# A change to a kernel

A Trainium2 kernel in Tile. Each change is traced through the code before it is run; then its result is given, and at the end why.

## The inputs

From the reference program:

~~~python
D_MODEL = 1024
BATCH = 1
SEQ = 1024
DEPTH = 2
N_MIXERS = 2
N_A_LAYERS = (DEPTH + 1) // 2
N_B_LAYERS = DEPTH // 2
HGRN_EXPAND = 128
HGRN_HEADS = D_MODEL // HGRN_EXPAND
HGRN_HEAD_K = HGRN_EXPAND
HGRN_HEAD_V = D_MODEL // HGRN_HEADS
HGRN_CHUNK = 32
CONV_WIDTH = 31
D_FF = 4 * D_MODEL
DEEPNORM_ALPHA = (2.0 * DEPTH) ** 0.25
DEEPNORM_BETA = (8.0 * DEPTH) ** -0.25
LN_EPS = 1e-5
RMS_EPS = 1e-6
GATE_EPS = 1e-6
kernel_name = "hgrn2_conformer_interleaved_deepnorm"
_drawn_inputs = setup_inputs
def setup_inputs(seed: int = 0) -> dict:
    key = jax.random.key(seed)
    ks = jax.random.split(key, 20)
    D, F, K = D_MODEL, D_FF, CONV_WIDTH
    beta = DEEPNORM_BETA
    def nrm(k, shape, scale):
        return jax.random.normal(k, shape, jnp.float32) * scale
    x = nrm(ks[0], (BATCH, SEQ, D), 1.0)
    ln_mix_g = 1.0 + nrm(ks[1], (DEPTH, D), 0.02)
    ln_mix_b = nrm(ks[2], (DEPTH, D), 0.02)
    ln_ffn_g = 1.0 + nrm(ks[3], (DEPTH, D), 0.02)
    ln_ffn_b = nrm(ks[4], (DEPTH, D), 0.02)
    ffn_w1 = nrm(ks[5], (DEPTH, D, F), D ** -0.5 * beta)
    ffn_w2 = nrm(ks[6], (DEPTH, F, D), F ** -0.5 * beta)
    col_scale = jnp.concatenate([jnp.ones((2 * D,), jnp.float32), jnp.full((D,), beta, jnp.float32),
                                 jnp.ones((D,), jnp.float32)])
    a_w_in = nrm(ks[7], (N_A_LAYERS, D, 4 * D), D ** -0.5) * col_scale
    a_lb_logits = nrm(ks[8], (N_A_LAYERS, D), 0.5)
    a_norm_g = 1.0 + nrm(ks[9], (N_A_LAYERS, D), 0.02)
    a_w_out = nrm(ks[10], (N_A_LAYERS, D, D), D ** -0.5 * beta)
    b_w_pw1 = nrm(ks[11], (N_B_LAYERS, D, 2 * D), D ** -0.5)
    b_b_pw1 = nrm(ks[12], (N_B_LAYERS, 2 * D), 0.02)
    b_w_dw = nrm(ks[13], (N_B_LAYERS, K, D), K ** -0.5)
    b_b_dw = nrm(ks[14], (N_B_LAYERS, D), 0.02)
    b_ln_g = 1.0 + nrm(ks[15], (N_B_LAYERS, D), 0.02)
    b_ln_b = nrm(ks[16], (N_B_LAYERS, D), 0.02)
    b_w_pw2 = nrm(ks[17], (N_B_LAYERS, D, D), D ** -0.5 * beta)
    b_b_pw2 = nrm(ks[18], (N_B_LAYERS, D), 0.02)
    return {"x": x, "ln_mix_g": ln_mix_g, "ln_mix_b": ln_mix_b, "ln_ffn_g": ln_ffn_g, "ln_ffn_b": ln_ffn_b,
            "ffn_w1": ffn_w1, "ffn_w2": ffn_w2,
            "a_w_in": a_w_in, "a_lb_logits": a_lb_logits, "a_norm_g": a_norm_g, "a_w_out": a_w_out,
            "b_w_pw1": b_w_pw1, "b_b_pw1": b_b_pw1, "b_w_dw": b_w_dw, "b_b_dw": b_b_dw,
            "b_ln_g": b_ln_g, "b_ln_b": b_ln_b, "b_w_pw2": b_w_pw2, "b_b_pw2": b_b_pw2}
def setup_inputs(seed=0):
    import zlib
    import numpy as np
    out = dict(_drawn_inputs(seed))
    spreads = {}
    factors = {'a_norm_g': 8.0,
     'b_b_pw1': 8.0,
     'b_b_dw': 7.133,
     'b_ln_g': 8.0,
     'b_ln_b': 8.0,
     'b_b_pw2': 4.16}
    for name, (base, spread) in spreads.items():
        noise = np.random.default_rng([zlib.crc32(name.encode()), seed]).standard_normal(out[name].shape)
        drawn = base * np.exp(spread * noise) if base else spread * noise
        out[name] = __import__('jax').numpy.asarray(drawn.astype(out[name].dtype))
    for name, factor in factors.items():
        out[name] = (out[name] * factor).astype(out[name].dtype)
    return out
~~~

## The kernel

This version passes the check below. Parts that the changes do not touch are left out, as marked.

~~~python
from contextlib import ExitStack
from math import prod
import concourse.bass as bass
import concourse.tile as tile
from concourse import mybir
from concourse.masks import make_identity
F32 = mybir.dt.float32
F32R = mybir.dt.float32r
I32 = mybir.dt.int32
AF = mybir.ActivationFunctionType
ALU = mybir.AluOpType
PSUM = bass.MemoryType.PSUM
P = 128
D = 1024
S = 1024
KB = D // P
H = 8
HT = 512
NTB = HT // P
TAPS = 31
PAD = TAPS - 1
NFC = 8
ALPHA = 4.0 ** 0.25
LN_EPS = 1e-5
RMS_EPS = 1e-6
GATE_EPS = 1e-6
QSCALE = 2.0**-30
NRM, LB, BPW1, BDW, CLG, CLB, TAP = 0, 8, 16, 32, 40, 48, 56
NPAR = TAP + KB * TAPS
KBYTES = 220
PAIRS = [("q", 0), ("q", 1), ("q", 2), ("q", 3), ("g", 0), ("q", 4), ("q", 5), ("q", 6), ("g", 1), ("q", 7), ("g", 2), ("g", 3)]
NPOOL = 12
SEQ = "P00 P01 P02 P03 P04 P05 P06 P07 P10 P11 P12 P13 N0 P14 F0 P15 S0 P16 P17 UA0 UA1 UA2 UA3 UA4 N1 UA5 F1 UA6 S1 UA7 UB0 UB1 UB2 UB3 UB4 UB5 UB6 UB7"
ORDER = (1, 2, 6, 5, 7, 3, 4)
class Ring:
    def __init__(self, views):
        self.views, self.at = list(views), 0
    def __call__(self):
        self.at += 1
        return self.views[(self.at - 1) % len(self.views)]
class Slots:
    def __init__(self, nc, vector, slots, raws=None, spare=None, rate=0, when=()):
        self.nc, self.vector, self.slots, self.raws = nc, vector, slots, raws
        self.queue, self.todo, self.behind = [], [], []
        self.spare, self.rate, self.when, self.made = spare, rate, when, 0
    def plan(self, aps):
        self.todo.extend(aps)
    def split(self, slot, raw, c=slice(None)):
        self.nc.scalar.copy(out=slot[:, 0, c], in_=raw[:, c])
        self.vector.tensor_tensor(out=slot[:, 1, c], in0=raw[:, c], in1=slot[:, 0, c].bitcast(F32), op=ALU.subtract)
    def load(self, pieces=1):
        src, slot = self.todo.pop(0), self.slots()
# ... lines 53 to 68 left out
    def count(self, slot):
        if self.spare:
            self.made += 1
            if self.made in self.when and self.made * self.rate // 8 > (self.made - 1) * self.rate // 8:
                self.spare(slot[:, 1, :1].bitcast(F32))
    def ahead(self, n):
        while self.todo and len(self.queue) < n:
            for _ in self.load():
                pass
    def take(self, n=1):
        self.ahead(n)
        got, self.queue = self.queue[:n], self.queue[n:]
        return got
class Forms(Slots):
    def __init__(self, nc, vector, slots, raws, sums, spare=None, rate=0, when=()):
        super().__init__(nc, vector, slots, raws, spare, rate, when)
        self.sums = sums
    def form(self, raw):
        slot = self.slots()
        self.split(slot, raw)
        self.queue.append(slot)
        self.count(slot)
    def add(self, x, y, out=None):
        out = self.sums() if out is None else out
        self.vector.tensor_tensor(out=out, in0=x, in1=y, op=ALU.add)
        return out
# ... lines 95 to 115 left out
    def ahead(self, n):
        while self.todo and len(self.queue) < n:
            units = self.todo[0]
            if isinstance(units[0], tuple):
                units = self.todo[0] = [self.unit(*u) for u in units]
            if all([next(u, units) is None for u in units]):
                continue
            self.todo.pop(0)
class Clocked:
    def __init__(self, engine, clock, cost):
        self.engine, self.clock, self.cost = engine, clock, cost
    def __getattr__(self, name):
        op = getattr(self.engine, name)
        def timed(*args, **kw):
            self.clock[0] += self.cost(name, args, kw)
            return op(*args, **kw)
        return timed
WAIT = object()
class Background:
    def __init__(self):
        self.jobs, self.pooled, self.chores = [], [], []
        self.pe, self.dve, self.pool, self.margin, self.hold = [0.0], [0.0], [0.0], 0.0, False
    def pump(self):
        now = self.pe[0] - self.margin
        while True:
            busy = False
            for jobs, clock in ((self.pooled, self.pool), (self.jobs, self.dve)):
                if jobs and clock[0] < now and not (self.hold and clock is self.pool):
                    busy |= self.step(jobs)
            if not busy:
                break
        for clock in (self.pool, self.dve):
            clock[0] = max(clock[0], now)
    @staticmethod
    def step(jobs):
        at = next(jobs[0], jobs)
        if at is jobs:
            jobs.pop(0)
        return at is not WAIT
    def flush(self, job):
        for jobs in (self.pooled, self.jobs):
            while job in jobs:
                self.step(jobs)
    def chore(self):
        if self.chores:
            self.chores.pop(0)()
    def done(self):
        while self.chores:
            self.chore()
def columns(ap):
    return prod(ap.shape[1:])
def vector_cost(name, args, kw):
    return 0.13 + columns(kw["out"] if "out" in kw else args[0]) / 900 if name != "bn_stats" else 0.65
def pool_cost(name, args, kw):
    return 0.1 + columns(kw["out"] if "out" in kw else args[0]) / 410
def tensor_cost(name, args, kw):
    return 0.013 + columns(args[0]) / 2390 if name == "matmul" else 0.112
def body(ctx, tc, d, out):
    nc = tc.nc
    cst = ctx.enter_context(tc.tile_pool(name="cst", bufs=1))
    stat = ctx.enter_context(tc.tile_pool(name="stat", bufs=4))
    dram = ctx.enter_context(tc.tile_pool(name="dram", bufs=1, space=bass.MemoryType.DRAM))
    space = ctx.enter_context(tc.tile_pool(name="space", bufs=1)).ring(KBYTES * 1024)
    banks = ctx.enter_context(tc.tile_pool(name="ps", bufs=1, space=PSUM)).tile([P, 8, HT], F32, name="ps")
    edge = [0]
    def view(kb, shape, dt=F32, name="t"):
        at, top = int(kb * 1024), KBYTES * 1024
        if at < edge[0]:
            if edge[0] < top:
                space.tile([P, (top - edge[0]) // 4], F32, name="gap")
            edge[0] = 0
        if at > edge[0]:
            space.tile([P, (at - edge[0]) // 4], F32, name="gap")
        edge[0] = at + (prod(shape) + 7) // 8 * 32
        return space.tile([P, *shape], dt, name=name)
    def ring(kbs, shape, name, dt=F32):
        return Ring([view(kb, shape, dt, name) for kb in kbs])
    def run(kb, n, size):
        return [kb + i * size for i in range(n)]
    def slots(kbs, name):
        return ring(kbs, (2, 1024), name, F32R)
    def raws(kbs, name="raw"):
        return ring(kbs, (1024,), name)
    def bank(ids):
        return Ring([banks[:, i] for i in ids])
    class Room:
        def __init__(self, parts, want):
            self.rings = {}
            parts = [list(p) for p in parts]
            for name, (shape, n, *dt) in sorted(want.items(), key=lambda w: -prod(w[1][0])):
                kb, at = (prod(shape) + 7) // 8 / 32, []
                for _ in range(n):
                    part = next(p for p in parts if p[1] - p[0] >= kb)
                    at.append(part[0])
                    part[0] += kb
                self.rings[name] = ring(at, shape, name, *dt)
        def __call__(self, name):
            return self.rings[name]()
# ... lines 214 to 218 left out
    def acc():
        return rings["mm"]()
    def aux():
        return rings["aux"]().rearrange("p (a b) -> p a b", a=NTB)
    def product(ps, parts, start=True):
        n = len(parts)
        for i, ((lh, ll), (rh, rl)) in enumerate(parts):
            tensor.matmul(ps, lh, rh, start=start and i == 0, stop=False, skip_group_check=not start)
            tensor.matmul(ps, lh, rl, start=False, stop=False, skip_group_check=not start)
            tensor.matmul(ps, ll, rh, start=False, stop=i == n - 1, skip_group_check=not start)
        bg.chore()
        bg.pump()
    def products(pss, lists):
        n = len(lists[0])
        for i in range(n):
            for ps, parts in zip(pss, lists):
                (lh, ll), (rh, rl) = parts[i]
                tensor.matmul(ps, lh, rh, start=i == 0, stop=False)
                tensor.matmul(ps, lh, rl, start=False, stop=False)
                tensor.matmul(ps, ll, rh, start=False, stop=i == n - 1)
    def two(t, *rest):
        return t[(slice(None), 0) + rest], t[(slice(None), 1) + rest]
    def narrow(w, xt):
        return [(two(w, slice(k * P, (k + 1) * P)), two(xt, k)) for k in range(KB)]
    def wide(xt, t, ws):
        return [(two(xt, k, slice(t * P, (t + 1) * P)), two(ws[k // 2], slice((k % 2) * HT, (k % 2 + 1) * HT))) for k in range(KB)]
    def half_x(kb, name):
        return view(kb, (2, KB, HT), F32R, name)
    order = ExitStack()
    order.enter_context(tc.manual_schedule(engines={getattr(mybir.EngineType, e) for e in ("PE", "Pool", "SP", "DVE", "Activation")}))
    par = cst.tile([P, NPAR], F32, name="par")
    ident = cst.tile([P, P], F32, name="ident")
    wide_t, rows = (HT,), (NTB, P)
    XF, VS, VO = {}, {}, {}
    x00, x10, x01, x11, t6 = [view(kb, (4, HT), F32, "xr") for kb in run(112, 5, 8)]
    a0, a1, a2, a3, s5 = [view(kb, (2, 1024), F32, "vr") for kb in run(152, 5, 8)]
    vd = [[dram.tile([P, NTB, HT], F32, name=f"vd{m}{n}") for n in range(2)] for m in range(2)]
    ticks, waiting = [0], []
    def later(n, job):
        if n:
            waiting.append((ticks[0] + n, job))
        else:
            job()
    def tick(n=1):
        for _ in range(n):
            ticks[0] += 1
            for at, job in [w for w in waiting if w[0] <= ticks[0]]:
                waiting.remove((at, job))
                job()
    sums = {}
    def block_sums(name, layer, c, after=None, gap=0):
        t = sums[name, layer, c] = dram.tile([4, P, 1024], F32, name=f"sum_{name}{layer}{c}")
        v, w = t.rearrange("a p n -> p a n"), d[name][layer, c].rearrange("a p n -> p a n")
        queue = nc.sync if after is not None else nc.gpsimd
        if after is not None:
            nc.sync.dma_start(out=t[0:4:2, 0, 0:1], in_=after)
        queue.dma_start(out=v[:, 0:2], in_=w[:, 0:4:2])
        later(gap // 2, lambda: queue.dma_start(out=v[:, 2:4], in_=w[:, 0:2]))
        parts = [lambda: nc.gpsimd.dma_start(out=v[:, 0:2], in_=w[:, 2:4], accum_op=ALU.add)]
        for i in (2, 3):
            parts.append(lambda i=i: nc.gpsimd.dma_start(out=v[:, i], in_=v[:, i - 1], accum_op=ALU.add, max_dma_last_dim=4096))
        for i, part in enumerate(parts):
            later((i + 1) * gap, part)
    to_sum = [(*of, c) for of in (("w2", 0), ("w2", 1)) for c in range(NFC)]
    def form(name, layer, c, i):
        w, t = d[name][layer, c], sums[name, layer, c]
        return {1: w[0], 2: w[1], 6: t[2], 5: t[1], 7: t[0], 3: t[3], 4: w[3]}[i]
    def cut(hi, lo, raw):
        nc.scalar.copy(out=hi, in_=raw)
        vector.tensor_tensor(out=lo, in0=raw, in1=hi.bitcast(F32), op=ALU.subtract)
    def form_x(i):
        XF[i] = view({1: 0, 2: 16, 6: 32, 5: 48, 7: 64, 3: 80, 4: 96}[i], (2, 4, HT), F32R, f"xf{i}")
    def form_v(i):
        at = {1: (80, 88), 2: (96, 104), 5: (192, 200), 6: (208, 80), 7: (192, 200), 3: (208, 184), 4: (192, 200)}[i]
        VS[i] = [view(kb, (2, 1024), F32R, "vw") for kb in at]
    def outs_v(i):
        VO[i] = [view({1: 64, 6: 144, 5: 112, 4: 136}[i] + 2 * t, wide_t, F32, "vo") for t in range(NTB)]
    def cut_x(i, raw, ks=range(4)):
        if i not in XF:
            form_x(i)
        for k in ks:
            cut(XF[i][:, 0, k], XF[i][:, 1, k], raw[:, k])
    def cut_v(i, raw):
        form_v(i)
        for j in range(2):
            cut(VS[i][j][:, 0], VS[i][j][:, 1], raw[:, j])
    def load_x(raw, n, k0):
        for k in (0, 2):
            nc.sync.dma_start(out=raw[:, k : k + 2], in_=d["xT"][n, :, k0 + k : k0 + k + 2, :])
    def load_v(raw, m, i0):
        for j in range(2):
            nc.sync.dma_start(out=raw[:, j], in_=d["wv"][2 * m + i0 // 2, j])
    def v_form(i):
        return [[(two(XF[i], k, slice(t * P, (t + 1) * P)), two(VS[i][k // 2], slice((k % 2) * HT, (k % 2 + 1) * HT))) for k in range(4)] for t in range(NTB)]
    def v_out(i, t):
        ps = banks[:, 4 + t] if i in (2, 5, 3) else banks[:, t]
        o = VO[{1: 1, 2: 1, 6: 6, 3: 6, 5: 5, 7: 5, 4: 4}[i]][t]
        if i in (1, 6, 5):
            nc.scalar.copy(out=o, in_=ps)
            return
        if i == 4:
            nc.scalar.activation(o, ps, AF.Copy, scale=-1.0)
        elif i == 7:
            vector.scalar_tensor_tensor(out=o, in0=o, scalar=-1.0, in1=ps, op0=ALU.mult, op1=ALU.subtract)
# ... lines 323 to 325 left out
        nc.sync.dma_start(out=vd[m][n][:, t, :], in_=o)
    def v_products(i, jobs=()):
        for t, parts in enumerate(v_form(i)):
            product(banks[:, 4 + t] if i in (2, 5, 3) else banks[:, t], parts, i in (1, 2, 5))
            v_out(i, t)
            if t < len(jobs):
                jobs[t]()
            tick(4)
    for k in range(4):
        nc.sync.dma_start(out=x00[:, k], in_=d["xT"][0, :, k, :])
        nc.sync.dma_start(out=a0[:, k // 2, (k % 2) * HT : (k % 2 + 1) * HT], in_=d["wv"][0, k // 2, :, (k % 2) * HT : (k % 2 + 1) * HT])
    load_x(x10, 0, 4)
    load_v(a1, 0, 2)
    form_x(1)
# ... lines 340 to 350 left out
    nc.sync.dma_start(out=par, in_=d["par"])
    make_identity(nc, ident)
    nhalf = cst.tile([P, 8], F32, name="nhalf")
    nc.gpsimd.memset(nhalf, -0.5)
    qs = cst.tile([P, 1], F32, name="qs")
    nc.gpsimd.memset(qs, QSCALE)
    def power_m_half(dst, src, n):
        nc.gpsimd.tensor_tensor(out=dst, in0=src, in1=nhalf[:, :n], op=ALU.pow)
    def add_v(out, x, y):
        for j in range(2):
            vector.tensor_tensor(out=out[:, j], in0=x[:, j], in1=y[:, j], op=ALU.add)
    def diff(out, x, y, ks):
        for k in ks:
            vector.tensor_tensor(out=out[:, k], in0=x[:, k], in1=y[:, k], op=ALU.subtract)
    def minus(out, x, y, ks):
        for k in ks:
            vector.scalar_tensor_tensor(out=out[:, k], in0=x[:, k], scalar=-1.0, in1=y[:, k], op0=ALU.mult, op1=ALU.subtract)
    cut_x(2, x10)
    cut_v(2, a1)
    diff(x00, x00, x01, (0,))
    for k in range(4):
        if k < 3:
            diff(x00, x00, x01, (k + 1,))
        cut_x(5, x00, (k,))
    add_v(s5, a2, a3)
    for t in range(NTB):
        v_out(1, t)
    cut_v(5, s5)
    def x6(*ks):
        minus(t6, x00, x11, ks)
        cut_x(6, t6, ks)
    def x7(*ks):
        diff(x01, x11, x01, ks)
        cut_x(7, x01, ks)
    def x4(*ks):
        minus(x10, t6, x10, ks)
        cut_x(4, x10, ks)
    v_products(2, [lambda: x6(0, 1), lambda: x6(2, 3), lambda: add_v(s5, s5, a0), lambda: cut_v(6, s5)])
    outs_v(5)
    lg = par[:, LB : LB + H]
    sm = cst.tile([P, 4, H], F32, name="sm")
    lb, oml, nrm = cst.tile([P, H], F32, name="lb"), cst.tile([P, H], F32, name="oml"), cst.tile([P, H], F32, name="nrm")
    def bounds():
        vector.tensor_tensor(out=sm[:, 0], in0=lg, in1=lg, op=ALU.subtract)
        nc.scalar.activation(sm[:, 1], sm[:, 0], AF.Exp)
        vector.reciprocal(sm[:, 2], sm[:, 1])
        vector.tensor_tensor(out=sm[:, 3], in0=sm[:, 1], in1=sm[:, 2], op=ALU.mult)
        vector.tensor_tensor(out=lb, in0=sm[:, 3], in1=sm[:, 3], op=ALU.subtract)
        vector.tensor_scalar(out=oml, in0=lb, scalar1=-1.0, scalar2=1.0, op0=ALU.mult, op1=ALU.add)
        vector.tensor_scalar(out=nrm, in0=par[:, NRM : NRM + H], scalar1=1.0 / QSCALE, scalar2=None, op0=ALU.mult)
    v_products(5, [lambda: x7(0, 1), lambda: x7(2, 3), lambda: add_v(a2, a2, a0), lambda: add_v(a1, a1, s5)])
    cut_v(7, a2)
    x4(0, 1, 2, 3)
    outs_v(6)
    v_products(6, [bounds])
    v_products(7, [lambda: cut_x(3, x11, (0, 1)), lambda: cut_x(3, x11, (2, 3)), lambda: cut_v(3, a1)])
    outs_v(4)
    od = [[dram.tile([P, HT], F32, name=f"od{h}{n}") for n in range(2)] for h in range(H)]
    zd = [dram.tile([P, H, HT], F32, name=f"zd{n}") for n in range(2)]
    fs = ring((152, 156, 128, 132), (2, HT), "fs", F32R)
    free = [view(kb, wide_t, F32, "pr") for kb in run(112, 5, 2)]
    total = view(122, wide_t, F32, "total")
    made, blocks_of, at_block, at_form = [], {}, [0], [0]
    def load_block():
        p, b = divmod(at_block[0], 4)
        if p < len(PAIRS) and free:
            at_block[0] += 1
            raw = blocks_of[p, b] = free.pop(0)
            nc.sync.dma_start(out=raw, in_=d["wp"][p, b])
    def make_form(wait=1):
        p, i = divmod(at_form[0], 7)
        if p == len(PAIRS):
            return
        at_form[0] += 1
        i, b, s = ORDER[i], [blocks_of.get((p, k)) for k in range(4)], fs()
        hi, lo = s[:, 0], s[:, 1]
        made.append(s)
        def plus(out, x, y):
            vector.tensor_tensor(out=out, in0=x, in1=y, op=ALU.add)
# ... lines 430 to 435 left out
        def low():
            vector.tensor_tensor(out=lo, in0=raw, in1=hi.bitcast(F32), op=ALU.subtract)
            if i == 2:
                plus(b[0], b[0], b[2])
            if i in (5, 7, 3, 4):
                free.append(raw)
                load_block()
        def high():
            nc.scalar.copy(out=hi, in_=raw)
            later(wait, low)
        later(wait if i in (6, 5) else 0, high)
    level_ps, out_ps = (banks[:, k : k + 2].rearrange("p k (a b) -> p (k a) b", b=P) for k in (3, 5))
    state_ps = banks[:, 7].rearrange("p (a b) -> p a b", b=P)
    qk, gates, vts = {}, {}, {}
    def mul(o, a, b):
        vector.tensor_tensor(out=o, in0=a, in1=b, op=ALU.mult)
    def cutout(t, at, dims):
        return bass.AP(tensor=t.tensor, offset=t.offset + at, ap=[t.ap[0], *dims])
    def load_values(i, at=None):
        h, half = divmod(i, 2)
        vts[i] = vs() if at is None else at
        nc.sync.dma_start(out=vts[i], in_=vd[h // 4][half][:, :, h % 4 * P : (h % 4 + 1) * P])
    def recurrence(h):
        B = qk[h]
        Q, K = B[:, 0], B[:, 1]
        n2 = 2 * HT
        F, T = p1("f"), p1("T")
        totals = {1: F}
        at = 0
        for n in (2, 4, 8, 16, 32, 64, 128):
            totals[n] = T[:, at : at + n2 // n]
            at += n2 // n
        def total(n):
            t = totals[n].rearrange("p (b s) -> p s b", s=2)
            mul(totals[2 * n], t[:, 0], t[:, 1])
        def scale(n):
            nb = n2 // (2 * n)
            o = cutout(Q, n, [[n2 - n, 2], [2 * n, nb], [1, n]])
            mul(o, o, cutout(totals[n], 0, [[1, 2], [2, nb], [0, n]]))
        def levels(a, b):
            for s in range(0, n2, P):
                tensor.matmul(level_ps[:, s // P, :], a[:, s : s + P], b[:, s : s + P], start=True, stop=True)
        def put(i):
            vector.copy_predicated(A, mask[:, i : i + 1, :].to_broadcast([P, 2 * NTB, P]).bitcast(I32), level_ps)
        vector.tensor_scalar(out=F, in0=K, scalar1=GATE_EPS, scalar2=None, op0=ALU.max)
        mul(Q, Q, F)
        total(1)
        later(1, lambda: nc.scalar.activation(K, K, AF.Identity, bias=qs, scale=-QSCALE))
        yield
        scale(1)
        yield
        total(2)
        scale(2)
        yield
        rt, kd = p1("rt"), p1("kd")
        total(4)
        vector.reciprocal(rt, totals[4])
        yield
        other, mine = [[n2 - 4, 2], [8, P], [1, 4]], [[n2 + 4, 2], [8, P], [1, 4]]
        nc.scalar.copy(out=cutout(kd, 4, other), in_=cutout(B, 4, other))
        mul(cutout(kd, 0, mine), cutout(B, 0, mine), cutout(rt, 0, [[1, 2], [2, P], [0, 4]]))
        yield
        scale(4)
        total(8)
        yield
        levels(K, Q)
        total(16)
        later(1, lambda: (scale(8), put(1)))
        yield
        levels(kd[:, 1], kd[:, 0])
        total(32)
        later(1, lambda: put(0))
        yield
        if h == H - 1:
            load_values(2 * h, F[:, :HT].rearrange("p (a b) -> p a b", a=NTB))
        levels(K, Q)
        total(64)
        later(1, lambda: scale(16))
        yield
        for n in (32, 64):
            for s in range(0, n2, 2 * n):
                c, r = divmod(s, P)
                tensor.matmul(level_ps[r : r + n, c, r + n : r + 2 * n], K[:, s : s + n], Q[:, s + n : s + 2 * n], start=True, stop=True)
            if n == 32:
                later(1, lambda: scale(32))
                yield
        dec = p1("dec")
        later(1, lambda: (scale(64), put(2), vector.tensor_copy(out=dec, in_=totals[P])))
        yield
        nk = 2 * NTB - 1
        for c in range(nk):
            tensor.transpose(level_ps[:, c, :], K[:, c * P : (c + 1) * P], ident)
        kt = p1("kt")
        later(1, lambda: nc.scalar.copy(out=kt[:, :nk], in_=level_ps[:, :nk]))
        if h == H - 1:
            load_values(2 * h + 1, F[:, HT:].rearrange("p (a b) -> p a b", a=NTB))
        yield
        o, on = F.rearrange("p (a b) -> p a b", b=P), kt.rearrange("p a b -> p (a b)")
        ready, states = set(), [None]
        def settle(half):
            ss = stat.tile([P, 2, 4], F32, tag="ss", name="ss")
            cs = range(half * NTB, half * NTB + NTB)
            for c in cs:
                nc.scalar.activation(o[:, c], out_ps[:, c, :], AF.Square, scale=1.0 / QSCALE, accum_out=ss[:, 0, c % NTB : c % NTB + 1])
            nc.gpsimd.tensor_scalar(out=ss[:, 1], in0=ss[:, 0], scalar1=1.0 / P, scalar2=RMS_EPS, op0=ALU.mult, op1=ALU.add)
            power_m_half(ss[:, 0], ss[:, 1], 4)
            def rest():
                for c in cs:
                    nc.scalar.activation(o[:, c], out_ps[:, c, :], AF.Copy, scale=ss[:, 0, c % NTB : c % NTB + 1])
                ready.add(half)
            later(3, rest)
        def give(half):
            while half not in ready:
                tick()
            part, cs = slice(half * HT, (half + 1) * HT), slice(half * NTB, half * NTB + NTB)
            for c in range(half * NTB, half * NTB + NTB):
                tensor.transpose(out_ps[:, c, :], o[:, c], ident)
            def end():
                nc.scalar.activation(on[:, part], out_ps[:, cs].rearrange("p a b -> p (a b)"), AF.Copy, scale=nrm[:, h : h + 1])
                if h == H - 1:
                    lastly[half] = on[:, part]
                    done[h, half] = ticks[0]
                else:
                    later(2, store)
            def store():
                nc.sync.dma_start(out=od[h][half], in_=on[:, part])
                done[h, half] = ticks[0]
            later(1, end)
        def values(c):
            return vts[2 * h + c // NTB][:, c % NTB]
        def outer(cs):
            for c in cs:
                tensor.matmul(state_ps[:, c % NTB], kt[:, c, :], values(c), start=True, stop=True)
        def chain(cs):
            for c in cs:
                new = p1("state")
                if c == 0:
                    vector.tensor_copy(out=new, in_=state_ps[:, 0])
                else:
                    vector.scalar_tensor_tensor(out=new, in0=states[c], scalar=dec[:, c : c + 1], in1=state_ps[:, c % NTB], op0=ALU.mult, op1=ALU.add)
                states.append(new)
        def attend(cs):
            for c in cs:
                tensor.matmul(out_ps[:, c, :], A[:, c, :], values(c), start=True, stop=c == 0)
                if c:
                    tensor.matmul(out_ps[:, c, :], Q[:, c * P : (c + 1) * P], states[c], start=False, stop=True)
        outer(range(NTB))
        later(1, lambda: chain(range(NTB)))
        yield
        attend(range(NTB))
        outer(range(NTB, nk))
        later(1, lambda: (chain(range(NTB, nk)), settle(0)))
        yield
        attend(range(NTB, 2 * NTB))
        later(1, lambda: settle(1))
        if h < H - 2:
            for half in range(2):
# ... lines 593 to 597 left out
    lastly, done, stored = {}, {}, {}
    recs, active, pace, alone = [], [], [0.0, 0.0], [False]
    LAG = 9
    def take():
        at = owners["at"] % 4
        owners["at"] += 1
        assert owners.get(at) not in gates, owners[at]
        owners[at] = None
        return p1("t"), at
    owners = {"at": 0}
    def silu(out, t, then):
        sg = p1("sq")
        nc.scalar.activation(sg, t, AF.Sigmoid)
        later(2, lambda: (mul(out, t, sg), then()))
    def evacuate(p, i, st, ps):
        kind, j = PAIRS[p]
        m, n = {2: (0, 0), 7: (1, 1), 3: (0, 1)}.get(i, (1, 0))
        def gate(t, at):
            def then():
                gates[2 * j + m, n] = t
                owners[at] = (2 * j + m, n)
            return then
        if i in (1, 6, 5):
            st[i] = take()
            nc.scalar.copy(out=st[i][0], in_=ps)
            return
        if kind == "q" and j not in qk:
            qk[j] = p1("qk")
        part = slice(n * HT, (n + 1) * HT)
        def gated_key(src, scale):
            K = qk[j][:, 1, part]
            nc.scalar.activation(K, src, AF.Sigmoid, scale=scale)
            nc.scalar.activation(K, K, AF.Identity, bias=lb[:, j : j + 1], scale=oml[:, j : j + 1])
        if i == 4:
            if kind == "q":
# ... lines 633 to 635 left out
            sg = p1("sq")
            nc.scalar.activation(sg, ps, AF.Sigmoid, scale=-1.0)
            later(2, lambda: (vector.scalar_tensor_tensor(out=t, in0=ps, scalar=-1.0, in1=sg, op0=ALU.mult, op1=ALU.mult), gate(t, at)()))
            return
        t, at = st[{2: 1, 7: 5, 3: 6}[i]]
# ... lines 641 to 644 left out
        if kind == "g":
            later(1, lambda: silu(t, t, gate(t, at)))
        elif m == 0:
            later(1, lambda: silu(qk[j][:, 0, part], t, lambda: None))
        else:
            later(1, lambda: gated_key(t, 1.0))
    turn_of = {"z": 0, "a": 1, "b": 2}
    def pair_product(p, i, f, st):
        ps = banks[:, st["banks"]["a" if i == 2 else "b" if i in (5, 3) else "z"]]
        for k in range(4):
            (lh, ll), (rh, rl) = two(f, slice(k * P, (k + 1) * P)), two(XF[i], k)
            group = {"skip_group_check": i not in (1, 2, 5)}
            tensor.matmul(ps, lh, rh, start=i in (1, 2, 5) and k == 0, stop=False, **group)
            tensor.matmul(ps, lh, rl, start=False, stop=False, **group)
            tensor.matmul(ps, ll, rh, start=False, stop=k == 3, **group)
            if k == 3:
                later(1, lambda: evacuate(p, i, st, ps))
            slot()
    def step():
        if recs and (not active or len(active) == 1 and LAG <= active[0][2] <= LAG + 1):
            active.append([recs[0], recurrence(recs.pop(0)), 0])
        if not active:
            return False
        if len(active) == 1 and not (active[0][0] == H - 1 and active[0][2] >= LAG):
            alone[0] = not alone[0]
            if alone[0]:
                return True
        one = active[0]
        if len(active) == 2 and active[0][2] - active[1][2] > LAG:
            one = active[1]
        one[2] += 1
        if next(one[1], one) is one:
            active.remove(one)
        return True
    def slot():
        tick()
        gate_turn()
        pace[0] += pace[1]
        if pace[0] >= 1:
            pace[0] = pace[0] - 1 if step() else 0.0
    to_load, loaded, to_gate = [], [], []
    def gate_turn():
        now = ticks[0]
        if to_load and len(loaded) < 2 and done.get(to_load[0], now) <= now - 7:
            at = to_load.pop(0)
            u = p1("u")
            nc.sync.dma_start(out=u, in_=od[at[0]][at[1]])
            loaded.append((at, u, now))
        if loaded and loaded[0][0] in gates and loaded[0][2] <= now - 9:
            (h, half), u, _ = loaded.pop(0)
            g = gates.pop((h, half))
            mul(g, u, g)
            def store():
                nc.sync.dma_start(out=zd[half][:, h, :], in_=g)
                stored[h, half] = ticks[0]
            later(2, store)
    oT, ws = [None, None], [[None] * 4, [None] * 4]
    def part_in(hi, lo, src):
        nc.scalar.copy(out=hi, in_=src)
        later(2, lambda: vector.tensor_tensor(out=lo, in0=src, in1=hi.bitcast(F32), op=ALU.subtract))
    staged = {}
    def fetch(n, kb):
        for i in range(4):
            staged[n, i] = view(kb + 4 * i, (1024,), F32, "raw")
            nc.sync.dma_start(out=staged[n, i], in_=d["wout"][n, i])
    def split_w(n, i, kb):
        ws[n][i] = view(kb, (2, 1024), F32R, "w")
        part_in(ws[n][i][:, 0], ws[n][i][:, 1], staged[n, i])
    def heads_in(half, a, b, kb):
        staged[half] = staged.get(half) or [view(kb + 4 * i, (2, HT), F32, "back") for i in range(3)]
        for h in range(a, b, 2):
            assert all(stored[k, half] <= ticks[0] - 4 for k in (h, h + 1))
            nc.sync.dma_start(out=staged[half][h // 2], in_=zd[half][:, h : h + 2, :])
    def split_heads(half, h):
        oT[half] = oT[half] or [half_x(32 * half, "oT")]
        o = oT[half][0]
        part_in(o[:, 0, h : h + 2], o[:, 1, h : h + 2], staged[half][h // 2])
    sixth = {}
    def bring(half):
        assert not loaded and not to_load and done[H - 2, half] <= ticks[0] - 4
        sixth[half] = p1("u")
        nc.sync.dma_start(out=sixth[half], in_=od[H - 2][half])
    def last_in(h, half, u):
        g = gates.pop((h, half))
        mul(u, u, g)
        later(1, lambda: part_in(oT[half][0][:, 0, h], oT[half][0][:, 1, h], u))
    def seam():
        plan = [
# ... lines 733 to 741 left out
        for n, job in plan:
            later(n, job)
    for _ in range(5):
        load_block()
    v_products(3, [lambda: cut_v(4, a3), make_form, make_form])
    v_products(4, [make_form])
    fs.views.append(view(160, (2, HT), F32R, "fs"))
    two_t, chunks = (2 * HT,), (2 * NTB, P)
    p1 = Room(
        ((144, 152), (164, 172), (136, 144), (172, KBYTES)),
        {
            "qk": ((2, 2 * HT), 3), "kd": ((2, 2 * HT), 1), "at": (chunks, 1), "f": (two_t, 1), "T": (two_t, 1), "kt": (chunks, 1), "t": (wide_t, 4),
            "sq": (wide_t, 2), "u": (wide_t, 2), "mask": ((3, P), 1), "rt": ((2 * P,), 1), "state": ((P,), 8), "dec": ((2 * NTB,), 2),
        },
    )
    vs = ring((124, 126), rows, "v")
    mask = p1("mask")
    A = p1("at")
    nc.sync.dma_start(out=mask, in_=d["mask"])
    nc.gpsimd.memset(A, 0.0)
    for i in range(2):
        load_values(i)
    make_form()
    tick(4)
    for p, (kind, j) in enumerate(PAIRS):
        st = {"banks": dict(turn_of)}
        turn_of = {"z": turn_of["a"], "a": turn_of["b"], "b": turn_of["z"]}
        pace[1] = 0.0 if p == 0 else 0.54 if p < 3 else 0.5
        if kind == "g" and p < len(PAIRS) - 1:
            to_load += [(2 * j, 0), (2 * j + 1, 1), (2 * j, 1), (2 * j + 1, 0)]
        if p == len(PAIRS) - 1:
            seam()
        for i in ORDER:
            if kind == "q" and i == 2:
                while any(a[0] <= j - 3 for a in active) or recs and recs[0] <= j - 3:
                    tick()
                    step()
            pair_product(p, i, made.pop(0), st)
            make_form()
            if (7 * p + ORDER.index(i)) % 6 == 1 and len(to_sum) > 4:
                block_sums(*to_sum.pop(0), gap=12)
        if kind == "q":
            later(4, lambda j=j: recs.append(j))
    early_out = ((0, 0), (1, 0), (2, 0))
    for k in range(KB):
        for (t, n), ps in zip(early_out, (banks[:, i] for i in range(3))):
            (lh, ll), (rh, rl) = wide(oT[0][0], t, ws[n])[k]
            tensor.matmul(ps, lh, rh, start=k == 0, stop=False)
            tensor.matmul(ps, lh, rl, start=False, stop=False)
            tensor.matmul(ps, ll, rh, start=False, stop=k == KB - 1)
            slot()
    while step():
        tick()
    tick(100)
    assert not waiting and not loaded and not to_load and not gates, (waiting, gates)
    order.close()
    oT = [o[0] for o in oT]
    def split(hi, lo, ps, scale=None):
        if scale is None:
            nc.scalar.copy(out=hi, in_=ps)
            vector.tensor_tensor(out=lo, in0=ps, in1=hi.bitcast(F32), op=ALU.subtract)
        else:
            nc.scalar.activation(hi, ps, AF.Copy, scale=scale)
            vector.scalar_tensor_tensor(out=lo, in0=ps, scalar=scale, in1=hi.bitcast(F32), op0=ALU.mult, op1=ALU.subtract)
    def vec(kb, name, layer):
        t = view(kb, (D,), F32, name)
        nc.sync.dma_start(out=t, in_=d[name][layer].partition_broadcast(P))
        return t
    def gain(kb, name, layer):
        return vec(kb, f"{name}_g", layer), vec(kb + 4, f"{name}_b", layer)
    def half_stats(bs, yt, j):
        vector.bn_stats(bs[:, j], yt[:, j * HT : (j + 1) * HT])
    def rstd_of(bs):
        mv = stat.tile([P, 5], F32, tag="mv", name="mv")
        vector.bn_aggr(mv[:, 0:2], bs)
        vector.tensor_scalar(out=mv[:, 2:3], in0=mv[:, 1:2], scalar1=LN_EPS, scalar2=None, op0=ALU.add)
        power_m_half(mv[:, 3:4], mv[:, 2:3], 1)
        return mv
    def moments(yt):
        bs = stat.tile([P, 2, 6], F32, tag="bs", name="bs")
        for j in range(2):
            half_stats(bs, yt, j)
        mv = rstd_of(bs)
        return mv[:, 0:1], mv[:, 3:4]
    def act_norm(yt, g, b, junk, behind=None):
        if behind is not None:
            nc.gpsimd.tensor_copy(out=junk[:, :1], in_=behind)
        m = stat.tile([P, 5], F32, tag="mv", name="mv")
        nc.scalar.activation(junk, yt, AF.Copy, accum_out=m[:, 0:1])
        vector.tensor_scalar(out=m[:, 1:2], in0=m[:, 0:1], scalar1=-1.0 / D, scalar2=None, op0=ALU.mult)
        nc.scalar.activation(junk, yt, AF.Square, bias=m[:, 1:2], accum_out=m[:, 2:3])
        vector.tensor_scalar(out=m[:, 3:4], in0=m[:, 2:3], scalar1=1.0 / D, scalar2=LN_EPS, op0=ALU.mult, op1=ALU.add)
        power_m_half(m[:, 4:5], m[:, 3:4], 1)
        vector.scalar_tensor_tensor(out=yt, in0=yt, scalar=m[:, 1:2], in1=g, op0=ALU.add, op1=ALU.mult)
        vector.scalar_tensor_tensor(out=yt, in0=yt, scalar=m[:, 4:5], in1=b, op0=ALU.mult, op1=ALU.add)
    def norm(yt, g, b):
        mu, rs = moments(yt)
        vector.scalar_tensor_tensor(out=yt, in0=yt, scalar=mu, in1=g, op0=ALU.subtract, op1=ALU.mult)
        vector.scalar_tensor_tensor(out=yt, in0=yt, scalar=rs, in1=b, op0=ALU.mult, op1=ALU.add)
    def turn(yt, xt, t, k0, nk):
        for k in range(0, nk, 4):
            pt = aux()
            for j in range(4):
                tensor.transpose(pt[:, j, :], yt[:, (k0 + k + j) * P : (k0 + k + j + 1) * P], ident)
            split(xt[:, 0, k : k + 4, t * P : (t + 1) * P], xt[:, 1, k : k + 4, t * P : (t + 1) * P], pt)
    def keep(half, t, src):
        nc.sync.dma_start(out=kept[half][t], in_=src)
    kept = [dram.tile([NTB, P, D], F32, name=f"kept{h}") for h in range(2)]
    hf = [[{i: dram.tile([P, 1024], F32, name=f"hf{l}_{c}_{i}") for i in ORDER} for c in range(NFC)] for l in range(2)]
    ha = [dram.tile([P, 2048], F32, name=f"ha{c}") for c in range(NFC)]
    ready = {}
    ahead = [("wpw1", (j, i)) for j in range(KB) for i in (1, 0)] + [("wpw2", (n, k)) for n in range(2) for k in range(4)] + [("w1", (i,)) for i in range(13)]
    def blocks(name, layer, c):
        return [d[name][layer, c, q] for q in range(4)]
    def forms_of(x, out, only=(5, 6, 7, 4)):
        t = {i: out(i) for i in only}
        if 5 in only:
            vector.tensor_tensor(out=t[5], in0=x[0][0], in1=x[0][1], op=ALU.subtract)
            vector.scalar_tensor_tensor(out=t[6], in0=t[5], scalar=-1.0, in1=x[1][1], op0=ALU.mult, op1=ALU.subtract)
        if 7 in only:
            vector.tensor_tensor(out=t[7], in0=x[1][1], in1=x[0][1], op=ALU.subtract)
        if 4 in only:
            vector.scalar_tensor_tensor(out=t[4], in0=t[6], scalar=-1.0, in1=x[1][0], op0=ALU.mult, op1=ALU.subtract)
        return t
# ... lines 866 to 880 left out
    def x1_form(t, i, src=None, k=0):
        turn(tt[t][i] if src is None else src, xf[i], t, k, 4)
    def x1_block(half, t):
        norm(y[half][:, t, :], g, b)
        if half == 0:
            bg.chores += [lambda: x1_form(t, 1, y[0][:, t, :]), lambda: x1_form(t, 2, y[0][:, t, :], 4)]
            return
        tt[t] = forms_of(yb[t], lambda i: (t4s if i == 4 else ts)(), (5, 6, 4))
        keep(0, t, y[0][:, t, :])
        if t < NTB - 1:
            bg.chores += [lambda: x1_form(t, 6), lambda: x1_form(t, 5)]
    for half in range(2):
        for t, n in early_out + ((0, 1), (1, 1), (3, 0), (2, 1), (3, 1)) if half == 0 else [(t, n) for t in range(NTB) for n in range(2)]:
            ps = acc()
            if half or (t, n) not in early_out:
                product(ps, wide(oT[half], t, ws[n]))
            yv = y[half][:, t, n * HT : (n + 1) * HT]
            vector.scalar_tensor_tensor(out=yv, in0=yv, scalar=ALPHA, in1=ps, op0=ALU.mult, op1=ALU.add)
            if n == 1:
                if half == 1 and t == 0:
                    early[0].ahead(1)
                x1_block(half, t)
                if half == 0 and t:
                    bg.chore()
    for e in early[1:]:
        e.ahead(2)
    def store(layer, c, i, q, src):
        dst = hf[layer][c][i].rearrange("p (q h n) -> p q h n", q=2, h=2)
        nc.sync.dma_start(out=dst if q is None else dst[:, q], in_=src)
    class Up:
        def __init__(self):
            self.zs, self.ws = bank((0, 1, 2, 5)), bank((6, 7))
            self.c = ring(run(56, 4, 2), wide_t, "c")
            self.hr = ring(run(168, 2, 8), (2, 2, HT), "hr")
            self.t = ring(run(184, 4, 2), (2, 256), "ht")
            self.of = {}
        def put(self, hr, m, n, t, src, scale):
            nc.scalar.activation(t, src, AF.Relu, scale=scale)
            nc.scalar.activation(hr[:, m, n], t, AF.Square)
        def settle(self, c):
            for q in range(2):
                self.first(self.of[c], q)
        def first(self, u, q):
            u["h", q] = self.hr()
            self.put(u["h", q], 0, 0, u[1, q], u[1, q], 1.0)
# ... lines 926 to 959 left out
        mine = hr if half == 0 else hr[:, :, 1]
# ... lines 961 to 979 left out
    def plan_down(layer, fw, fh):
        fw.plan([form("w2", layer, c, i) for i in ORDER for c in range(NFC)])
        fh.plan([hf[layer][c][i] for i in ORDER for c in range(NFC)])
    def down_all(y, fw, fh, after, then=None, first=None):
        z, w = [banks[:, gi] for gi in range(4)], [banks[:, 4 + gi] for gi in range(4)]
        place = {1: (0, 0, ALU.add), 2: (0, 0, ALU.add), 6: (0, 1, ALU.add), 5: (1, 1, ALU.subtract), 7: (1, 1, ALU.subtract)}
        place.update({3: (0, 1, ALU.add), 4: (1, 0, ALU.subtract)})
        def one(gi, i, f, h, start=False):
            half, tb = divmod(gi, 2)
            def tok(q):
                return slice(q * HT + half * 256 + tb * P, q * HT + half * 256 + (tb + 1) * P)
            parts = [(two(hp, tok(q)), two(fp, slice(q * HT, (q + 1) * HT))) for fp, hp in zip(f, h) for q in range(2)]
            product((w if i in (2, 5, 3) else z)[gi], parts, start)
        def into(gi, i):
            half, tb = divmod(gi, 2)
            m, n, op = place[i]
            yv, ps = y[half][:, n * 2 + tb, m * HT : (m + 1) * HT], (w if i in (2, 5, 3) else z)[gi]
            if i in (1, 6, 5, 4):
                vector.scalar_tensor_tensor(out=yv, in0=yv, scalar=ALPHA, in1=ps, op0=ALU.mult, op1=op)
            else:
                vector.tensor_tensor(out=yv, in0=yv, in1=ps, op=op)
# ... lines 1001 to 1032 left out
    def spare(after):
        if not hold:
            return
        slot, raw = hold
        now = stat.tile([P, 2, 4], F32, tag="ss", name="ss")[:, 0, :1]
        nc.vector.tensor_copy(out=now, in_=after)
        if staged:
# ... lines 1040 to 1042 left out
            ready[key] = tuple(dram.tile([P, 1024], F32, name=f"ready{len(ready)}_{i}") for i in range(2))
# ... lines 1044 to 1054 left out
    def x1_late(t):
        turn(y[1][:, t, :], xf[3], t, 4, 4)
        tt[t].update(forms_of(yb[t], lambda i: t7s(), (7,)))
        x1_form(t, 7)
        keep(1, t, y[1][:, t, :])
# ... lines 1060 to 1086 left out
    def residual(after):
        for half in range(2):
            for t in range(NTB):
                nc.gpsimd.tensor_copy(out=y[half][:, t, :1], in_=after)
                nc.sync.dma_start(out=y[half][:, t, :], in_=kept[half][t])
    xa, xb = half_x(64, "xa"), half_x(112, "xb")
    x2T, sT, x3T = [xa, xb], [xa, xb], [xa, None]
    def to_conv(half, t):
        def normed():
            if half == 0 and t % 2:
                norm(y[half][:, t, :], g, b)
            else:
                act_norm(y[half][:, t, :], g, b, (wa if half else fw).raws(), x2T[0][:, 1, KB - 1, 2 * P - 1 : 2 * P].bitcast(F32) if half else None)
            keep(half, t, y[half][:, t, :])
        if half == 0:
            normed()
        else:
            bg.chores.append(normed)
        bg.chores.append(lambda: turn(y[half][:, t, :], x2T[half], t, 0, KB))
    wa = Slots(nc, vector, slots([192, 200, 208, 96, 104, 176], "wa"), raws(run(20, 3, 4)))
    steps = [(w[:-1], int(w[-1])) for w in SEQ.split()]
    def plan_conv():
        for op, i in steps:
            if op in ("P0", "P1"):
                wa.plan([ready["wpw1", (i, 1)], ready["wpw1", (i, 0)]])
            elif op == "S":
                wa.plan([ready["wpw2", (n, k)] for n in range(2) for k in range(4)])
            elif op[0] == "U":
                wa.plan([ready.get(("w1", (4 * i + j,)) if op == "UA" else None, d["w1"][4 * i + j]) for j in range(4)])
        wa.ahead(2)
# ... lines 1117 to 1150 left out
    def tap(j, i):
        return par[:, TAP + j * TAPS + i : TAP + j * TAPS + i + 1]
# ... lines 1153 to 1167 left out
    def convolve(half, j, u, sums, other):
# ... lines 1169 to 1184 left out
        def back():
            pt = aux()
            for t in range(NTB):
                tensor.transpose(pt[:, t, :], cb[:, t * P : (t + 1) * P], ident)
            nc.scalar.copy(out=ct[half][:, :, j * P : (j + 1) * P], in_=pt)
            turned[0] += 1
            if j % 4 == 3:
                if j == 3:
                    cs[half] = stat.tile([P, NTB, 2, 6], F32, tag="cs", name="cs", bufs=1)
                for t in range(NTB):
                    half_stats(cs[half][:, t], ct[half][:, t, :], j // 4)
        late.append(back)
    def normalise(half):
# ... lines 1198 to 1201 left out
        mv = stat.tile([P, NTB, 5], F32, tag="mv4", name="mv", bufs=2)
# ... lines 1203 to 1219 left out
    def finish(half):
        st = sT[half]
        def one(j):
            pt = rings["aux"]()
            for t in range(NTB):
# ... lines 1225 to 1245 left out
        def back(t):
            turn(y[:, t, :], xt, t, 0, KB)
# ... lines 1248 to 1297 left out
        def end():
            for n in range(2):
                c = slice(n * HT, (n + 1) * HT)
                vector.scalar_tensor_tensor(out=yt[:, c], in0=yt[:, c], scalar=mu, in1=g[:, c], op0=ALU.subtract, op1=ALU.mult)
                vector.scalar_tensor_tensor(out=yt[:, c], in0=yt[:, c], scalar=rs, in1=b[:, c], op0=ALU.mult, op1=ALU.add)
                nc.sync.dma_start(out=out[r0 : r0 + P, c], in_=yt[:, c])
# ... lines 1304 to 1312 left out
    def cols(m, n):
        return m.reshape(KB, P, n, P).transpose(2, 1, 0, 3)
    def wide(m):
        return m.reshape(4, 2, P, 2, HT).transpose(3, 0, 2, 1, 4)
# ... lines 1317 to 1328 left out
    def chan(v):
        return v.reshape(-1, P).T
# ... lines 1331 to 1347 left out
def kernel(**inputs):
# ... lines 1349 to 1352 left out
    for name, a in _layout(inputs).items():
        arrays[f"in_{name}_dram"] = a
        aps[name] = nc.dram_tensor(f"in_{name}_dram", a.shape, mybir.dt.from_np(a.dtype), kind="ExternalInput").ap()
    out = nc.dram_tensor("out_0_dram", (S, D), F32, kind="ExternalOutput").ap()
# ... lines 1357 to 1361 left out
~~~

## The check

Each version is built for the chip and then run in the instruction-level simulator with its race detector on. The run must end, and the outputs must be finite and agree with the reference within bounds. A version can fail by a data race, a semaphore race, a deadlock, NaN or inf, wrong values, a read of memory that it has not written, or a refusal by the build. The simulator fills memory that was never written with NaN and refuses most reads of bytes that still belong to an earlier tile. Tile gives a tile its slot at its first write; tiles of one tag take their slots in the order in which the code first writes them, while other ready work may be reordered; a deadlock over slots is found when the kernel is built.

## Change 1, to the kernel above

~~~diff
--- before.py
+++ after.py
@@ -382,9 +382,6 @@
     def x7(*ks):
         diff(x01, x11, x01, ks)
         cut_x(7, x01, ks)
-    def x4(*ks):
-        minus(x10, t6, x10, ks)
-        cut_x(4, x10, ks)
     v_products(2, [lambda: x6(0, 1), lambda: x6(2, 3), lambda: add_v(s5, s5, a0), lambda: cut_v(6, s5)])
     outs_v(5)
     lg = par[:, LB : LB + H]
@@ -400,9 +397,9 @@
         vector.tensor_scalar(out=nrm, in0=par[:, NRM : NRM + H], scalar1=1.0 / QSCALE, scalar2=None, op0=ALU.mult)
     v_products(5, [lambda: x7(0, 1), lambda: x7(2, 3), lambda: add_v(a2, a2, a0), lambda: add_v(a1, a1, s5)])
     cut_v(7, a2)
-    x4(0, 1, 2, 3)
+    minus(x10, t6, x10, range(4))
     outs_v(6)
-    v_products(6, [bounds])
+    v_products(6, [lambda: cut_x(4, x10, (0, 1)), lambda: cut_x(4, x10, (2, 3)), bounds])
     v_products(7, [lambda: cut_x(3, x11, (0, 1)), lambda: cut_x(3, x11, (2, 3)), lambda: cut_v(3, a1)])
     outs_v(4)
     od = [[dram.tile([P, HT], F32, name=f"od{h}{n}") for n in range(2)] for h in range(H)]
@@ -488,14 +485,14 @@
         scale(2)
         yield
         rt, kd = p1("rt"), p1("kd")
+        other, mine = [[n2 - 4, 2], [8, P], [1, 4]], [[n2 + 4, 2], [8, P], [1, 4]]
         total(4)
         vector.reciprocal(rt, totals[4])
-        yield
-        other, mine = [[n2 - 4, 2], [8, P], [1, 4]], [[n2 + 4, 2], [8, P], [1, 4]]
         nc.scalar.copy(out=cutout(kd, 4, other), in_=cutout(B, 4, other))
+        yield
         mul(cutout(kd, 0, mine), cutout(B, 0, mine), cutout(rt, 0, [[1, 2], [2, P], [0, 4]]))
-        yield
         scale(4)
+        yield
         total(8)
         yield
         levels(K, Q)
@@ -524,9 +521,9 @@
         yield
         nk = 2 * NTB - 1
         for c in range(nk):
-            tensor.transpose(level_ps[:, c, :], K[:, c * P : (c + 1) * P], ident)
+            tensor.transpose(out_ps[:, c, :], K[:, c * P : (c + 1) * P], ident)
         kt = p1("kt")
-        later(1, lambda: nc.scalar.copy(out=kt[:, :nk], in_=level_ps[:, :nk]))
+        later(1, lambda: nc.scalar.copy(out=kt[:, :nk], in_=out_ps[:, :nk]))
         if h == H - 1:
             load_values(2 * h + 1, F[:, HT:].rearrange("p (a b) -> p a b", a=NTB))
         yield
@@ -665,16 +662,14 @@
             active.append([recs[0], recurrence(recs.pop(0)), 0])
         if not active:
             return False
-        if len(active) == 1 and not (active[0][0] == H - 1 and active[0][2] >= LAG):
+        if not (len(active) == 1 and active[0][0] == H - 1 and active[0][2] >= LAG):
             alone[0] = not alone[0]
             if alone[0]:
                 return True
-        one = active[0]
-        if len(active) == 2 and active[0][2] - active[1][2] > LAG:
-            one = active[1]
-        one[2] += 1
-        if next(one[1], one) is one:
-            active.remove(one)
+        for one in list(active):
+            one[2] += 1
+            if next(one[1], one) is one:
+                active.remove(one)
         return True
     def slot():
         tick()
@@ -766,7 +761,7 @@
     for p, (kind, j) in enumerate(PAIRS):
         st = {"banks": dict(turn_of)}
         turn_of = {"z": turn_of["a"], "a": turn_of["b"], "b": turn_of["z"]}
-        pace[1] = 0.0 if p == 0 else 0.54 if p < 3 else 0.5
+        pace[1] = 0.0 if p == 0 else 0.6 if p < 3 else 0.5
         if kind == "g" and p < len(PAIRS) - 1:
             to_load += [(2 * j, 0), (2 * j + 1, 1), (2 * j, 1), (2 * j + 1, 0)]
         if p == len(PAIRS) - 1:
~~~

### Trace

1. The diff in order.
- `x4` goes. `minus(x10, t6, x10, range(4))` stays before `outs_v(6)`, and the two halves of `cut_x(4, …)` become jobs of `v_products(6)`. `bounds` moves from job 0 to job 2. Buffers: x10 (120..128 KiB), t6 (144..152), XF[4] (96..112), VO[6] (144..152).
- In `recurrence`, the copy into `kd` moves one yield earlier. `scale(4)` joins the `mul`, and `total(8)` is alone.
- Transposes of K and the copy to `kt` use `out_ps` (banks 5, 6) instead of `level_ps` (banks 3, 4).
- `step()` toggles `alone` in all cases but the last head alone, and then advances every active head.
- Pace for p = 1, 2 goes from 0.54 to 0.6.

2. Value stage. `t6` shares 144..152 with `outs_v(6)`. The last reader of t6 is `minus(x10, t6, x10, range(4))`, written before `outs_v(6)`, so Tile sees a plain WAR. XF[4] at 96..112 shares bytes with VS[2] (96, 104), whose last reader is `v_products(2)`. x10 at 120..128 is next covered by `total` (122), created after `v_products(7)`; both `cut_x(4, x10, …)` calls come in jobs 0 and 1 of `v_products(6)`. `form_x(4)` runs once, by `if i not in XF`. Slices (0, 1) and (2, 3) cover k = 0..3 before `v_products(4)`.

3. Could view order deadlock? VO[6][1..3] are created before XF[4] but written after its first write. VO[6] needs only t6 released and XF[4] only VS[2]; all those readers are written earlier. Neither waits on the other, so there is no cycle. `bounds` has three jobs against four trips of t, so all run; outside `bounds`, `lb`, `oml` and `nrm` are first read in the pair phase.

4. kd. Calls of one head are: 4 = total(4), reciprocal, copy; 5 = mul, scale(4); 6 = total(8); 7 = levels. The count of yields is unchanged. The copy reads Q at 4+8k and K at 8k. Q is final after scale(2) in call 3, and K's Identity was queued by `later(1, …)` in call 1. `scale(4)` alters Q at 4+8k, after the copy; `mul` reads Q at 8k and K at 4+8k, before `scale(4)` in the same call. Level 8 reads Q and K in call 7 as needed. The previous head read `kd` in its call 8, long before this call 4.

5. out_ps within a head. Call 12 writes chunks 0..6; the copy to `kt` runs one tick later; `attend(range(NTB))` first rewrites out_ps in call 14. Effective calls are at least one tick apart, as `slot()`, the tail loop and the `while any` loop all tick. Operand shapes match: both views are `[P, 8, P]`. ACT may read PSUM. Each `attend` chunk opens with start=True and closes before the next chunk opens, so the clearing of bits over a bank, which the Trainium skill's PSUM page describes, breaks no partial sum.

6. out_ps between heads. Does a previous head still hold it? The older head leads by 9 or 10 (step 7). Its `settle(1)` and gives follow call 15; the lines after `for half in range(2):` are left out. For the last two heads: H-1 loads values into `F[:, :HT]` in call 9 and `F[:, HT:]` in call 12, and F is `o` for H-2, so H-2's `give` must already lie before those writes. With H-2 at call 15 when H-1 is at 5, call 12 is many ticks later, and `end` needs one tick.

7. Lockstep pairs (older, young) with lead 9, no tick between them: (10,1): young writes F and T[0:512]; older's pending `scale(32)` reads T[960:992]. (11,2): older's pending `scale(64)` and dec copy read T[992:1016]; young reads F. (12,3): out_ps against T. (14,5): pending `settle(0)` writes F, which the young head last read in call 2. (15,6): older's attend reads A; young's first `put` comes after call 7. (16,7): older gives in out_ps, young in level_ps. With lead 10 the same order holds: (14,4) leaves F free, and (15,5) precedes the put at 7. The ring of 8 states holds 7 per head, and dec has 2.

8. Does the pairing still catch its window 9..10? Count t from p = 1. Head 0 is appended at t = 4; pace 0.6 gives steps at 4, 6, 8, 9, 11, 13…; step 18 (t = 33) brings head 0 to 9. Head 1 was available at t = 32 and joins at step 19 (t = 34). Step 32 falls at t = 56 with 16 calls, then steps come every 2 slots: call 17 at t = 60. Reading the gives as calls 16 and 17, head 0 ends there, just as q3's `while any(a[0] <= j - 3 …)` is tested. That count rests on left-out lines.

9. Onward, one call per 4 slots: head 1 reaches 9 at t = 64, head 2 joins at 66; head 3 at 102. Head 3 has count 10 at t = 140 and would move to 11 at t = 144. Head 4 is appended by the tick of t = 144 (140 + 4), before `step()`, so it joins with lead 10. Head 5 joins at 178, head 6 at 214. Head 6 has 10 at t = 252 and head 7 arrives at 256, joining in the same way. Both tight joins succeed. If one were missed, the older head would run on alone: slower, and timing assertions could notice.

10. Other rings. `qk` holds 3: the guard at q5, q6, q7 (t = 144, 172, 228) finds heads 2, 3, 4 finished (call 17 at about t = 132, 168, 208). `kt` as `on`: stored 3 ticks after the give, while the next head writes `kt` at its call 12, several calls later. `take()` asserts on gates; head outputs arrive at near the former times, so gates drain at the same rate as far as printed.

11. Late phase. Head 7 is alone from about t = 280 and reaches 9 near 288, then advances each step, 2 ticks per call; `later(1)` jobs still precede the next call. In the tail, one tick per call keeps `later(1)` in time, but `give` waits on `ready`. The `seam` plan that times the asserts (`done[H - 2, half] <= ticks[0] - 4`) is left out; head 6 reaches call 15 near t = 272, before seam begins at 280.

12. Weighing: no printed access loses its order. The riskiest new access is K's transposes into `out_ps`, closed by the copy at `later(1, …)` ahead of `attend` in call 14 and by the lead of at least 9 over the next head. What remains is a build assertion in the left-out seam timing. The forecast is a pass.

Verdict before the run: it passes the check (chance of passing: 84 in 100).

### Result

The version passed the check. It also gave the right result on a Trainium2 chip.

## Why change 1 passed

A near version deadlocked:

~~~text
DeadlockException: Deadlock detected!
Tile at_750 (needed by I-779, InstMemset from kernel.py::759) is waiting for a slot of tag 'ring_66_107' of pool 'space' (bufs=1); live tiles on the bytes of that tag's free slots: vr_84.
Tile vo_411 (needed by I-427, InstTensorCopy from kernel.py::317) is waiting for a slot of tag 'ring_66_55' of pool 'space' (bufs=1); live tiles on the bytes of that tag's free slots: xr_80.
If tiles on the same bytes must be live at the same time, give one of them other bytes, for example with offset= or a larger ring window.
  line 1356, in kernel: with tile.TileContext(nc, schedule_with_timeline_sim=True) as tc, ExitStack() as ctx:
~~~

From that version to this one:

~~~diff
--- before.py
+++ after.py
@@ -383,7 +383,4 @@
         diff(x01, x11, x01, ks)
         cut_x(7, x01, ks)
-    def x4(*ks):
-        minus(x10, t6, x10, ks)
-        cut_x(4, x10, ks)
     v_products(2, [lambda: x6(0, 1), lambda: x6(2, 3), lambda: add_v(s5, s5, a0), lambda: cut_v(6, s5)])
     outs_v(5)
@@ -401,6 +398,7 @@
     v_products(5, [lambda: x7(0, 1), lambda: x7(2, 3), lambda: add_v(a2, a2, a0), lambda: add_v(a1, a1, s5)])
     cut_v(7, a2)
+    minus(x10, t6, x10, range(4))
     outs_v(6)
-    v_products(6, [lambda: x4(0, 1), lambda: x4(2, 3), bounds])
+    v_products(6, [lambda: cut_x(4, x10, (0, 1)), lambda: cut_x(4, x10, (2, 3)), bounds])
     v_products(7, [lambda: cut_x(3, x11, (0, 1)), lambda: cut_x(3, x11, (2, 3)), lambda: cut_v(3, a1)])
     outs_v(4)
@@ -671,5 +669,4 @@
         for one in list(active):
             one[2] += 1
-            print('STEP',one[0],one[2],ticks[0])
             if next(one[1], one) is one:
                 active.remove(one)
@@ -765,5 +762,4 @@
         st = {"banks": dict(turn_of)}
         turn_of = {"z": turn_of["a"], "a": turn_of["b"], "b": turn_of["z"]}
-        print('PAIR',p,ticks[0])
         pace[1] = 0.0 if p == 0 else 0.6 if p < 3 else 0.5
         if kind == "g" and p < len(PAIRS) - 1:
~~~

The change could most easily have broken in the bytes 144..152 KiB. `t6` lives there, and so do the four `VO[6]` views from `outs_v(6)`. The passing version writes `minus(x10, t6, x10, range(4))` before `v_products(6)`. Every read of `t6` therefore stands ahead of the first `nc.scalar.copy(out=o, in_=ps)` in `v_out(6, 0)`. Only `cut_x(4, …)` is deferred, and it reads `x10`, not `t6`.

The near version put the whole of `x4` into jobs 0 and 1, which run after `v_out(6, 0)`. That copy had to wait for the last reader of `t6`, in `x4(2, 3)`. On Vector that reader stood behind the subtraction of `x4(0, 1)`. The subtraction needs the ACT copy of `cut_x`, and that copy stood behind the `v_out` copy.

The message fits. `vo_411`, needed by I-427 InstTensorCopy, waits on `xr_80`: that is `t6`, the fifth `xr` view and the only one on the bytes of `VO[6]`. `at_750` waiting on `vr_84` (likely `a3`, read later by `cut_v(4, a3)`) looks like a consequence.

The deciding rule comes from the stated check and the message: a tile takes its bytes at its first write, once the earlier tile there is released. The in-order engine streams come from `tc.manual_schedule`. The other differing lines are prints.

The trace in hindsight. The forecast was right. Steps 2 and 3 decide it: the last reader of `t6` is written before `VO[6]`, and there is no cycle.

Step 2, "x10 … is next covered by `total` (122)": 120..122 goes first to the fifth `free` view; both come after `v_products(7)`.

Step 1, "in all cases but the last head alone": the exception also needs `active[0][2] >= LAG`, so below that count the last head alone still toggles, as step 11 has it. Step 3, "`bounds` has three jobs": the three jobs are those of `v_products(6)`, and `bounds` is the third.

Step 4, "`scale(4)` alters Q at 4+8k": its outer step `n2 - n` also reaches K at 8k. The copy still precedes it and `mul` reads K at 4+8k, so the order holds.

Step 12 ranks the transposes into `out_ps` as riskiest; the near version broke at `t6` under `VO[6]`.

The recounted step times of steps 8 and 9 hold. Steps 6, 8 and 11 rested on left-out lines for the gives and `seam`; the pass settles that no assertion there fired.

To carry over. When work is deferred past the first write of tiles that reuse a buffer's bytes, check that every read of the old buffer is still written before that first write. If one is not, follow the in-order engine streams for a cycle.
